# A change to a kernel

A Trainium2 kernel in Tile for eight cores. Each change is traced through the code before it is run; then its result is given, and at the end why.

## The inputs

From the reference program:

~~~python
D_MODEL = 2048
BATCH = 1
SEQ = 256
DEPTH = 2
N_MIXERS = 2
N_LAYERS_A = (DEPTH + 1) // 2
N_LAYERS_B = DEPTH // 2
CHUNK = 128
SGU_WIDTH = D_MODEL
SGU_GROUP = 128
SGU_HEADS = SGU_WIDTH // SGU_GROUP
SSM_WIDTH = D_MODEL
SSM_GROUP = 16
SSM_HEADS = SSM_WIDTH // SSM_GROUP
SSM_STATE = 64
DT_MIN = 1e-3
DT_MAX = 1e-1
FFN_HIDDEN = 5632
CONV_WIDTH = 3
EPS = 1e-6
kernel_name = 'hybrid_sgu_s5_convffn'
_first_inputs = setup_float32
~~~

The reference program's inputs, by name, type and shape, before any split over the cores:

~~~text
x: bfloat16 [1, 256, 2048]
norm_mix_g: bfloat16 [2, 2048]
norm_ffn_g: bfloat16 [2, 2048]
a_w_in: bfloat16 [1, 2048, 4096]
a_g_v: bfloat16 [1, 2048]
a_w_s: bfloat16 [1, 16, 128, 128]
a_b_s: bfloat16 [1, 16, 128]
a_w_out: bfloat16 [1, 2048, 2048]
b_w_in: bfloat16 [1, 2048, 2048]
b_a_re: bfloat16 [1, 128, 64]
b_a_im: bfloat16 [1, 128, 64]
b_log_dt: bfloat16 [1, 128]
b_b_re: bfloat16 [1, 128, 64, 16]
b_b_im: bfloat16 [1, 128, 64, 16]
b_c_re: bfloat16 [1, 128, 16, 64]
b_c_im: bfloat16 [1, 128, 16, 64]
b_d: bfloat16 [1, 2048]
b_w_glu: bfloat16 [1, 2048, 4096]
f_w_up: bfloat16 [2, 2048, 11264]
f_conv_w: bfloat16 [2, 3, 11264]
f_conv_b: bfloat16 [2, 11264]
f_w_down: bfloat16 [2, 5632, 2048]
final_g: bfloat16 [2048]
~~~

## The kernel

This version passes the check below. Parts that the changes do not touch are left out, as marked.

~~~python
import math
from concourse import mybir
import concourse.bass as bass
from concourse.masks import make_identity
BF = mybir.dt.bfloat16
F16 = mybir.dt.float16
F32 = mybir.dt.float32
I32 = mybir.dt.int32
ALU = mybir.AluOpType
ACTF = mybir.ActivationFunctionType
AX = mybir.AxisListType
ET = mybir.EngineType
# ... lines 13 to 15 left out
HID = 704
# ... lines 17 to 20 left out
def input_shard_spec():
    return {
        "a_g_v": (None, ALLAX),
        "a_w_s": (None, ALLAX, None, None),
        "a_b_s": (None, ALLAX, None),
# ... lines 26 to 37 left out
def kernel(tc, ins, outs):
    nc = tc.nc
    out = outs[0]
    V, S, P, T = nc.vector, nc.scalar, nc.gpsimd, nc.tensor
    with (
        tc.sbuf_pool(name="const", bufs=1) as cp,
        tc.sbuf_pool(name="work", bufs=2) as kp,
        tc.psum_pool(name="pmm", bufs=4) as pm,
        tc.psum_pool(name="pdn", bufs=4) as pd,
    ):
        def psm(shape, dt=F32, name="pm"):
            return pm.tile(shape, dt, name=name, tag="pm")
        def psd(shape, dt=F32, name="pd"):
            return pd.tile(shape, dt, name=name, tag="pd")
        def const(shape, dt, name):
            return cp.tile(shape, dt, name=name)
        def work(shape, dt, name, tag=None, bufs=2):
            return kp.tile(shape, dt, name=name, tag=tag or name, bufs=bufs)
        pid = nc.sync.partition_id()
        bufN = [const([128, 8, 2, 130], F16, f"bufN{h}") for h in range(4)]
        bufH = [[const([128, 8, 2, 128], BF, f"bufH{h}{s}") for s in range(3)] for h in range(2)]
        NST = 12
        gst = [const([128, 8, 1], F32, f"gst{i}") for i in range(NST)]
        shared = [*bufN, *bufH[0], *bufH[1], *gst]
# ... lines 62 to 66 left out
        idb = const([128, 128], BF, "idb")
        make_identity(nc, idb[:])
        idf = const([128, 128], F32, "idf")
        V.tensor_copy(idf[:], idb[:])
        idh = const([128, 128], F16, "idh")
        V.tensor_copy(idh[:], idb[:])
        onf = const([128, 128], F32, "onf")
        V.memset(onf[:], 1.0)
        gmd = const([128, 1], F32, "gmd")
        mhalf = const([128, 1], F32, "mhalf")
        V.memset(mhalf[:], -0.5)
        hm = [[const([128, 2, 128], BF, f"hm{h}{s}") for s in range(3)] for h in range(2)]
        for h in range(2):
            P.memset(hm[h][2][64:128, 1, :], 0.0)
        nmsg = [const([128, 2, 130], F16, f"nmsg{h}") for h in range(2)]
        P.memset(nmsg[0][:, :, 0:2], 0.0)
# ... lines 83 to 89 left out
        def carver(flat):
            at = [0]
            def carve(shape, dt):
# ... lines 93 to 100 left out
                names = "abcde"[:len(shape)]
                return a.rearrange(f"p ({' '.join(names)}) -> p {' '.join(names)}", **dict(zip(names, shape)))
            return carve
        in_upv = carver(upv[:].rearrange("p k c -> p (k c)"))
        in_dn = carver(dn[:].rearrange("p r i c -> p (r i c)"))
        pend = []
        def wload(dst, src, depth=4):
            i = nc.sync.dma_start(dst, src)
            if len(pend) >= depth:
                tc.add_manual_dep(i.ins, pend[-depth].ins.name, mybir.DependencyInfo(mybir.DependencyClass.Sync, mybir.DependencyReason.DATA), reason="paced weights")
            pend.append(i)
        kpc = lambda a: a.rearrange("(k p) c -> p k c", p=128)
        def load_up(l, depth, part=slice(0, 4)):
            wu = ins["f_w_up"]
            for dst, c0, n in ((up0[:, :, 0:256], 0, 256), (up0[:, :, 256:512], FH, 256), (upg, 256, 448), (upv, FH + 256, 448))[part]:
                for k0 in range(0, 16, 4):
                    wload(dst[:, k0:k0 + 4, :], kpc(wu[l, 128 * k0:128 * k0 + 512, bass.ds(pid * HID + c0, n)]), depth)
        def load_dn(l, depth):
            wd = ins["f_w_down"][l].rearrange("(r q) c -> q r c", r=8)
            for i in range(6):
                n = 128 if i < 5 else 64
                wload(dn[0:n, :, i, :], wd[128 * i:128 * i + n], depth)
        xin = ins["x"]
        xr = [in_upv([2048], BF) for h in range(2)]
        for h in range(2):
            nc.sync.dma_start(xr[h], xin[0, 128 * h:128 * h + 128, :])
        w_in = ins["a_w_in"]
        for c0, s0 in ((256, 2048), (0, 0)):
            for k0 in range(0, 16, 8):
                wload(wA[:, k0:k0 + 8, c0:c0 + 256], kpc(w_in[0, 128 * k0:128 * k0 + 1024, bass.ds(pid * 256 + s0, 256)]), 8)
        wload(wA[:, :, 512:768], kpc(ins["a_w_out"][0]), 8)
        gr4 = const([64, 128], BF, "gr4")
        for i, nm in enumerate(("norm_mix_g", "norm_ffn_g")):
            S.dma_start(gr4[32 * i:32 * i + 32, :], ins[nm][:].rearrange("l (k p) -> (l k) p", p=128))
        wsr = const([128, 2, 128], BF, "wsr")
# ... lines 136 to 143 stand in the diff
        P.dma_start(a3[:, 1, :], ins["b_a_im"][0].rearrange("(q e) p -> q (e p)", e=2))
        P.dma_start(ldt[:], ins["b_log_dt"][0].rearrange("(q e) -> q e", e=2))
        P.dma_start(gr[6:8, :], ins["b_d"][0, :].rearrange("(k p) -> k p", p=128))
        xsh = in_upv([2, 256], BF)
        braw = in_dn([2, 8, 16], BF)
        craw = in_dn([2, 2, 64], BF)
# ... lines 150 to 164 stand in the diff
            tc.manual_schedule(engines={ET.PE, ET.DVE, ET.Activation, ET.Pool}),
        ):
            nsem = [0]
            def allgather(dst, src, pat):
                sem = cc.sems[nsem[0]]
                nsem[0] += 1
                inc = cc.remote_dma_broadcast_einops(dst, src, remote_sem=sem, repeat=pat)
                cc.wait_inc(sem, inc, acquire=[dst])
            nst = [0]
            def gather_stat(st):
                g = gst[nst[0] % NST]
                nst[0] += 1
                allgather(g[:], st, "R p f -> S p R f")
                return g[:].rearrange("p r f -> p (r f)")
            def rsq(src, name, add_eps=True):
                if add_eps:
                    e = work([128, 1], F32, "rsqe")
                    V.tensor_scalar(e[:], src, 2048 * EPS, None, op0=ALU.add)
                    src = e[:]
                r = work([128, 1], F32, name)
                P.tensor_tensor(r[:], src, mhalf[:], op=ALU.pow)
                return r
            def bcast_cols(r, scale, pool=psd):
                dg = work([128, 128], F32, "dg", tag="m5", bufs=6)
                V.tensor_scalar(dg[:], idf[:], r, scale, op0=ALU.mult, op1=ALU.mult)
                ps = pool([128, 128], name="rb")
                T.matmul(ps[:], onf[:], dg[:], start=True, stop=True)
                return ps
            ga64 = const([64, 1], F32, "ga64")
            V.tensor_reduce(ga64[:], gr4[:], op=ALU.max, axis=AX.X, apply_absolute_value=True)
            ps = psm([1, 64])
            T.transpose(ps[:], ga64[:], idf[0:64, 0:64])
            ps16 = psm([128, 16], BF)
            T.transpose(ps16[:], gr4[0:16, :], idb[0:16, 0:16])
            g16 = const([128, 16], F32, "g16")
            V.tensor_copy(g16[:], ps16[:])
            gm1 = const([1, 4], F32, "gm1")
            V.tensor_reduce(gm1[:], ps[:].rearrange("p (g k) -> p g k", k=16), op=ALU.max, axis=AX.X)
            V.tensor_scalar(gm1[:], gm1[:], TINY, None, op0=ALU.max)
            ps = psm([128, 4])
            T.matmul(ps[:], onf[0:1, :], gm1[:], start=True, stop=True)
# ... lines 206 to 212 stand in the diff
                ss = work([128, 2], F32, "xss")
                j1 = plain(bufH[0][1])
                S.activation(j1[:, 0:1024], xr[h][:, 0:1024], ACTF.Square, accum_out=ss[:, 0:1])
                j2 = plain(bufH[0][2])
                V.scalar_tensor_tensor(j2[:, 0:1024], xr[h][:, 1024:2048], 1.0, xr[h][:, 1024:2048], op0=ALU.mult, op1=ALU.mult, accum_out=ss[:, 1:2])
                s1 = work([128, 1], F32, "xs1")
                V.scalar_tensor_tensor(s1[:], ss[:, 0:1], 2048 * EPS, ss[:, 1:2], op0=ALU.add, op1=ALU.add)
                r = rsq(s1[:], "xrr", False)
# ... lines 221 to 227 stand in the diff
                    S.activation(xn, xr[h][:, 512 * q:512 * q + 512], ACTF.Copy, scale=xsc[h][:])
                    ps = psd([128, 4, 128], F16)
# ... lines 230 to 241 stand in the diff
                for i in range(3):
                    T.transpose(ps[:, i, :], af[:, i, :], idf[0:8, 0:8])
                pr3 = const([128, 3, 8], F32, "pr3")
                V.tensor_copy(pr3[:], ps[:])
# ... lines 246 to 251 stand in the diff
                P.iota(mi32[:, 9:NM], pattern=[[8, 33]], base=-8, channel_multiplier=0)
                mul = const([128, NM], F32, "mul")
                V.tensor_copy(mul[:], mi32[:])
                MAGIC = 12582912.0
                def frac(dst, src, tmp):
                    V.tensor_scalar(tmp, src, MAGIC, None, op0=ALU.add)
                    V.tensor_scalar(tmp, tmp, -MAGIC, None, op0=ALU.add)
                    V.tensor_tensor(dst, src, tmp, op=ALU.subtract)
                sm = lambda nm: const([128, 8], F32, nm)
# ... lines 261 to 280 stand in the diff
                rotc = ang[:, 1, :, 9:NM]
                rneg = const([128, 8, 33], F32, "rneg")
                V.tensor_scalar(rneg[:], ang[:, 0, :, 9:NM], -1.0, None, op0=ALU.mult)
                rsn = (rneg[:], ang[:, 0, :, 9:NM])
                smul = const([128, 2, 8, 17], F32, "smul")
# ... lines 286 to 291 stand in the diff
                V.tensor_tensor(q1[:], li, li, op=ALU.mult)
                V.tensor_tensor(den[:], den[:], q1[:], op=ALU.add)
                V.reciprocal(den[:], den[:])
                V.tensor_scalar(am1[:], pw[:, 0, :, 1], -1.0, None, op0=ALU.add)
                V.tensor_tensor(q1[:], am1[:], lr, op=ALU.mult)
                V.tensor_tensor(q2[:], ai_, li, op=ALU.mult)
                V.tensor_tensor(q1[:], q1[:], q2[:], op=ALU.add)
                V.tensor_tensor(qr[:], q1[:], den[:], op=ALU.mult)
                V.tensor_tensor(q1[:], ai_, lr, op=ALU.mult)
# ... lines 301 to 307 stand in the diff
                V.tensor_tensor(bt[:, 0], braw[:, 0], b3(qr[:]), op=ALU.mult)
                V.tensor_tensor(bt[:, 1], braw[:, 1], b3(qi[:]), op=ALU.mult)
                V.tensor_tensor(bb[:, 0], bt[:, 0], bt[:, 1], op=ALU.subtract)
# ... lines 311 to 317 stand in the diff
                    V.tensor_reduce(mhp[:, e:e + 1], i4[:, :, e, :], op=ALU.add, axis=AX.XY)
                mpr = const([128, 4], F32, "mpr")
                V.tensor_reduce(mpr[:], idf[:].rearrange("p (q c) -> p q c", c=32), op=ALU.add, axis=AX.X)
                ce = const([128, 2, 2, 128], BF, "ce")
                ps = psm([128, 4, 128], BF)
                for ri in range(2):
                    for t in range(2):
                        cpad = work([128, 2, 64], BF, "cpad")
                        V.tensor_tensor(cpad[:], craw[:, ri, t, :].unsqueeze(1).to_broadcast([128, 2, 64]), mhp[:].unsqueeze(2).to_broadcast([128, 2, 64]), op=ALU.mult)
                        T.transpose(ps[:, 2 * ri + t, :], cpad[:].rearrange("p a b -> p (a b)"), idb[:])
                V.tensor_copy(ce[:].rearrange("p a b c -> p (a b) c"), ps[:])
                cu = in_kk([2, 8, 16], F32)
                ce5 = ce[:].rearrange("p r t (q e c) -> p r (t q) e c", e=2, c=16)
                for e in range(2):
                    for ri in range(2):
                        V.tensor_copy(cu[64 * e:64 * e + 64, ri], ce5[64 * e:64 * e + 64, ri, :, e, :])
                cen = const([128, 2, 128], BF, "cen")
                V.tensor_scalar(cen[:], ce[:, 1], -1.0, None, op0=ALU.mult)
                mhn = const([128, 2], F32, "mhn")
                V.tensor_scalar(mhn[:], mhp[:], -1.0, None, op0=ALU.mult)
                xe = const([128, 2, 8, 8, 32], BF, "xe")
                ye = const([128, 2, 8, 8, 32], BF, "ye")
                tab = xT5[:].rearrange("p r n t c -> p (r n t c)").bitcast(F32).rearrange("p (a n q c) -> p a n q c", a=2, n=8, q=8)
                def power_apply(dst, src, p0, neg):
                    bt4 = lambda a: a.unsqueeze(1).to_broadcast([128, 8, 8, 16])
                    pt4 = lambda ri: pw[:, ri, :, p0:p0 + 8].rearrange("p q n -> p n q").unsqueeze(3).to_broadcast([128, 8, 8, 16])
# ... lines 344 to 357 stand in the diff
                    for n in range(0, 8, 2):
                        ps = psm([128, 4, 128], BF)
# ... lines 360 to 366 stand in the diff
                        t = a % 2
                        xs = lambda ri: xe[:, ri, n + a // 2, 4 * t:4 * t + 4, :].rearrange("p q c -> p (q c)")
                        T.matmul(ps[:, a, :], xs(0), ce[:, 0, t, :], start=True, stop=False)
# ... lines 370 to 395 stand in the diff
            vt, vst, ut, ust = [], [], [], []
            for h in range(2):
                psv = psm([128, 256], name="psv")
                for k in range(16):
                    T.matmul(psv[:], xT[h][:, k, :], wA[:, k, 256:512], start=k == 0, stop=k == 15)
                v = in_dn([256], F32)
                S.activation(v[:], psv[:], ACTF.Gelu_apprx_tanh, scale=gmx[:, 0:1])
                st = work([128, 1], F32, "vst")
                vj = work([128, 256], F32, "vj", tag="t1k", bufs=5)
                S.activation(vj[:], v[:], ACTF.Square, accum_out=st[:])
                vst.append(gather_stat(st[:]))
# ... lines 407 to 412 stand in the diff
                u = in_dn([256], F32)
                S.activation(u[:], psu[:], ACTF.Gelu_apprx_tanh, scale=gmx[:, 0:1])
                ut.append(u)
                um = work([128, 1], F32, "um")
                V.tensor_reduce(um[:], u[:], op=ALU.max, axis=AX.X, apply_absolute_value=True)
                V.tensor_scalar(um[:], um[:], sbd[:], TINY, op0=ALU.mult, op1=ALU.max)
                ust.append(gather_stat(um[:]))
            wsT = const([128, 2, 128], BF, "wsT")
            ps = psm([128, 2, 128], BF)
            for i in range(2):
                T.transpose(ps[:, i, :], wsr[:, i, :], idb[:])
            V.tensor_copy(wsT[:], ps[:])
            P.affine_select(out=wsT[:], in_=wsT[:], pattern=[[0, 2], [1, 128]], compare_op=ALU.is_ge, fill=0.0, base=0, channel_multiplier=-1)
            for h in range(2):
                ps = psm([128, 2, 128], BF)
                for m in range(2):
# ... lines 429 to 434 stand in the diff
                vr = work([128, 256], F16, "vr", tag="m5", bufs=6)
                V.tensor_scalar(vr[:], vt[h][:], rv[:], SQD, op0=ALU.mult, op1=ALU.mult)
                bd = reduce1(nc, work, ust[h], ALU.max, "bd")
                f = work([128, 1], F32, "f")
                V.reciprocal(f[:], bd)
                V.tensor_scalar(ut[h][:], ut[h][:], f[:], US_TOP, op0=ALU.mult, op1=ALU.mult)
                ps = psm([128, 256], name="pss")
                for i in range(2):
                    T.matmul(ps[:, 128 * i:128 * i + 128], wsT[:, i, :], vr[:, 128 * i:128 * i + 128], start=True, stop=True)
                sg = work([128, 256], F32, "sg", tag="t1k", bufs=5)
                V.tensor_tensor(sg[:], ps[:], gvb[:], op=ALU.mult)
# ... lines 446 to 452 stand in the diff
                um = work([128, 2, 128], F16, "usm", tag="m5", bufs=6)
                S.copy(um[:], ps[:])
                allgather(usb[h], um[:], "R p m t -> S p R m t")
                ps = bcast_cols(bd, 1.0 / US_TOP)
# ... lines 457 to 464 stand in the diff
                T.transpose(ps[:, i, :], cwr[:, 128 * i:128 * i + 128], idb[0:16, 0:16])
            cw = const([128, 6, 2, 2, 4], F32, "cw")
            for l in range(2):
                V.tensor_copy(cw[:, :, l, :, 0:3], ps[:, :, 6 * l:6 * l + 6].rearrange("p i (v g) -> p i g v", g=2))
            V.tensor_copy(cw[:, :, :, :, 3], ps[:, :, 12:16].rearrange("p i (l g) -> p i l g", g=2))
            V.tensor_scalar(cw[:, :, :, 1, :], cw[:, :, :, 1, :], 0.5, None, op0=ALU.mult)
            for l in range(2):
                V.tensor_scalar(cw[:, :, l, :, 0:3], cw[:, :, l, :, 0:3], gmx[:, 2 * l + 1:2 * l + 2], None, op0=ALU.mult)
            cmx = const([128, 2, 4], F32, "cmx")
            for g in range(2):
                V.tensor_copy(cmx[64 * g:64 * g + 64], cw[64 * g:64 * g + 64, 5, :, g, :])
            stt, ghs = {}, {}
            def pub_stat(h, gi):
                sq = work([128, 2, 128], F32, "sq", tag="t1k", bufs=5)
                S.activation(sq[:], hres[:, h], ACTF.Square)
                ps = psd([128, 1], name="pst")
                for m in range(2):
                    T.matmul(ps[:], sq[:, m, :], onf[:, 0:1], start=m == 0, stop=m == 1)
                st = work([128, 1], F32, "hst")
                V.tensor_scalar(st[:], ps[:], 256 * EPS, None, op0=ALU.add)
                stt[h] = gather_stat(st[:])
                gh = work([128, 2, 128], F32, "gh")
                for m in range(2):
                    S.activation(gh[:, m, :], hres[:, h, m, :], ACTF.Copy, scale=gT[:, 2 * gi + m:2 * gi + m + 1])
                ghs[h] = gh
            def pub_msg(h, dst):
                r = rsq(reduce1(nc, work, stt[h], ALU.add, "hs1"), "hr", False)
                rb = bcast_cols(r[:], SQD)
                if h == 1:
                    V.tensor_copy(nmsg[1][:, :, 0:2], nmsg[0][:, :, 128:130])
                V.tensor_tensor(nmsg[h][:, :, 2:130], ghs[h][:], rb[:].unsqueeze(1).to_broadcast([128, 2, 128]), op=ALU.mult)
                allgather(dst[:], nmsg[h][:], "R p m t -> S p R m t")
            flat = lambda b: b[:].rearrange("p r m t -> p (r m) t")
            def a_out(h):
                ps = psm([128, 2, 128])
                w = usb[h].rearrange("p r m t -> p (r m) t")
                for m in range(2):
                    for k in range(16):
                        T.matmul(ps[:, m, :], wA[:, k, 512 + 128 * m:640 + 128 * m], w[:, k, :], start=k == 0, stop=k == 15)
# ... lines 504 to 509 stand in the diff
                    if i < 2:
                        wg, wv = up0[:, :, 128 * i:128 * i + 128], up0[:, :, 256 + 128 * i:384 + 128 * i]
                    else:
                        wg, wv = upg[:, :, 128 * i - 256:128 * i - 128], upv[:, :, 128 * i - 256:128 * i - 128]
                    ps = psm([128, 2, 130], name="pup")
                    for a, w in enumerate((wg, wv)):
                        for k in range(16):
                            T.matmul(ps[:, a, :], w[:, k, :], hn[:, k, :], start=k == 0, stop=k == 15)
                    zs = [(ps[:, a, :], cw[:, i, l, a, :]) for a in range(2)]
                else:
                    ps = psm([128, 130], name="pup")
                    for k in range(16):
# ... lines 522 to 546 stand in the diff
                    for m in range(2):
                        for r in range(8):
                            for i in range(2):
                                T.matmul(pss[m][:], dn[:, r, 2 * s + i, 128 * m:128 * m + 128], bufH[h][s][:, r, i, :],
                                         start=s == 0 and r == 0 and i == 0, stop=s == 2 and r == 7 and i == 1)
                for m in range(2):
                    V.tensor_tensor(hres[:, h, m, :], hres[:, h, m, :], pss[m][:], op=ALU.add)
            def ffn_down_tok(h):
                ps = psd([128, 256], name="pdt")
                for s in range(3):
                    for r in range(8):
                        for i in range(2):
# ... lines 559 to 565 stand in the diff
                for t in range(2):
                    for k in range(16):
                        T.matmul(ps[:, t, :], wA[:, k, 128 * t:128 * t + 128], hT[:, k, :], start=k == 0, stop=k == 15)
                u32 = work([128, 2, 128], F32, "u32")
                V.tensor_scalar(u32[:], ps[:], gmx[:, 2:3], None, op0=ALU.mult)
                ub = work([128, 2, 16, 8], BF, "ub", tag="m5", bufs=6)
                S.activation(ub[:].rearrange("p t k j -> p t (k j)"), ps[:], ACTF.Copy, scale=gmx[:, 2:3])
                sq = [psd([128, 2, 2, 16], name=f"sq{q}") for q in range(4)]
                for t in range(2):
                    for ri in range(2):
# ... lines 576 to 586 stand in the diff
                gg = work([128, 2, 8, 17], F32, "gg")
                if h == 0:
                    V.memset(sp[:, :, :, 0:1], 0.0)
                else:
                    V.tensor_copy(sp[:, :, :, 0:1], s5["g"][:, :, :, 16:17])
# ... lines 592 to 609 stand in the diff
            def s5_out(h):
                u32, yp, hb = s5[h]
                for t in range(2):
# ... lines 613 to 619 stand in the diff
                gy = work([128, 2, 128], BF, "gy", tag="m5", bufs=6)
                S.activation(gy[:], y[:], ACTF.Gelu_apprx_tanh)
                allgather(gyb[h], gy[:], "R p m t -> S p R m t")
            def glu(h):
                yT = gyb[h].rearrange("p r m t -> p (r m) t")
                pg = [psm([128, 2, 128], name=f"pg{gv}") for gv in range(2)]
                for gv in (1, 0):
                    for m in range(2):
                        for k in range(16):
                            c = 256 + 256 * gv + 128 * m
                            T.matmul(pg[gv][:, m, :], wA[:, k, c:c + 128], yT[:, k, :], start=k == 0, stop=k == 15)
                th = work([128, 2, 128], F32, "gth", tag="t1k", bufs=5)
                S.activation(th[:], pg[1][:], ACTF.Tanh, scale=0.5)
                fm = lambda a: a.rearrange("p m t -> p (m t)")
                V.scalar_tensor_tensor(fm(th[:]), fm(th[:]), 1.0, fm(pg[0][:]), op0=ALU.add, op1=ALU.mult)
                V.scalar_tensor_tensor(fm(hres[:, h]), fm(th[:]), 0.5, fm(hres[:, h]), op0=ALU.mult, op1=ALU.add)
            def to_tok(h):
                ps = psd([128, 2, 128], name="ptk")
                for m in range(2):
                    T.transpose(ps[:, m, :], hres[:, h, m, :], idf[:])
                S.copy(htok[:, h, :], ps[:].rearrange("p m t -> p (m t)"))
            def final(h):
                msg = work([128, 256], BF, "fmsg", tag="m5", bufs=6)
                V.tensor_copy(msg[:], htok[:, h, :])
                st = work([128, 1], F32, "fst")
                fj = work([128, 256], F32, "fj", tag="t1k", bufs=5)
                S.activation(fj[:], htok[:, h, :], ACTF.Square, accum_out=st[:])
                allgather(bufF[h], msg[:], "R p f -> S p R f")
                s1 = reduce1(nc, work, gather_stat(st[:]), ALU.add, "fs1")
# ... lines 649 to 666 stand in the diff
            load_dn(0, 3)
            wload(wA[:, :, 0:256], kpc(ins["b_w_in"][0]), 2)
            for gv in range(2):
# ... lines 670 to 678 stand in the diff
                if i == 4:
                    pub_msg(0, bufN[2])
                up_pair(0, 1, i)
            load_up(1, 2)
            s5["src"] = [bufN[2], bufN[3]]
            s5_in(0)
            ffn_down_T(1)
            load_dn(1, 2)
            pub_stat(1, 1)
            s5_out(0)
            pub_msg(1, bufN[3])
            s5_in(1)
            glu(0)
            pub_stat(0, 2)
            to_tok(0)
            s5_out(1)
            pub_msg(0, bufN[0])
# ... lines 696 to 702 stand in the diff
            for i in range(1, 6):
                up_pair(1, 0, i)
            for i in range(6):
                if i == 2:
                    ffn_down_tok(0)
                    final(0)
                up_pair(1, 1, i)
            ffn_down_tok(1)
            final(1)
def reduce1(nc, work, src, op, name):
    t = work([128, 1], mybir.dt.float32, name)
    nc.vector.tensor_reduce(t[:], src, op=op, axis=mybir.AxisListType.X)
    return t[:]
~~~

## The check

Each version is built for the chip and then run in the instruction-level simulator with its race detector on. The run must end, and the outputs must be finite and agree with the reference within bounds. A version can fail by a data race, a semaphore race, a deadlock, NaN or inf, wrong values, a read of memory that it has not written, or a refusal by the build. The simulator fills memory that was never written with NaN and refuses most reads of bytes that still belong to an earlier tile. Tile gives a tile its slot at its first write; tiles of one tag take their slots in the order in which the code first writes them, while other ready work may be reordered; a deadlock over slots is found when the kernel is built. The race detector takes semaphore waits and drains, with what follows from them, as order. Queue order serves between TensorE's matmuls and transposes, except in the row-tile case below; on another engine it does not order a compute instruction's write after an earlier compute instruction's read, whatever the distance. It also counts as data races, when nothing orders them, two engines on one PSUM bank and 32-partition quadrant, reads included; two matmuls from different row tiles of one tiling mode into one bank and quadrant; and two Pool instructions in which different Q7 cores both read or both write the same 16 partitions, the cores being counted from each operand's start partition. A wait on an engine's compute instruction covers its earlier compute instructions. Most reads of SBUF or PSUM bytes last written under another tensor's name are refused, padding included.

## Change 1, to the kernel above

~~~diff
--- before.py
+++ after.py
@@ -136,8 +136,9 @@
         S.dma_start(wsr[:], ins["a_w_s"][0].rearrange("h t s -> t h s"))
         gvb = const([128, 256], BF, "gvb")
         S.dma_start(gvb[:], ins["a_g_v"][0, :].partition_broadcast(128))
-        gr = const([10, 128], BF, "gr")
-        S.dma_start(gr[8:10, :], ins["a_b_s"][0])
+        gr = const([8, 128], BF, "gr")
+        bsr = const([2, 128], BF, "bsr")
+        S.dma_start(bsr[:], ins["a_b_s"][0])
         a3 = const([8, 2, 128], BF, "a3")
         ldt = const([8, 2], BF, "ldt")
         P.dma_start(a3[:, 0, :], ins["b_a_re"][0].rearrange("(q e) p -> q (e p)", e=2))
@@ -150,15 +151,15 @@
         cwr = const([16, 768], BF, "cwr")
         fcw, fcb = ins["f_conv_w"], ins["f_conv_b"]
         def late_loads():
-            pidp = nc.gpsimd.partition_id()
-            for i, (nm, l) in enumerate((("norm_ffn_g", 0), ("norm_mix_g", 1), ("norm_ffn_g", 1))):
-                P.dma_start(gr[2 * i:2 * i + 2, :], ins[nm][l, bass.ds(pidp * 256, 256)].rearrange("(k p) -> k p", p=128))
-            P.dma_start(xsh, xin[0, :, bass.ds(pidp * 256, 256)].rearrange("(h p) c -> p h c", p=128))
-            P.dma_start(cwr[0:12, 0:704], fcw[:].rearrange("l v (g c) -> (l v g) c", g=2)[:, bass.ds(pidp * HID, 704)])
-            P.dma_start(cwr[12:16, 0:704], fcb[:].rearrange("l (g c) -> (l g) c", g=2)[:, bass.ds(pidp * HID, 704)])
             for ri, nm in enumerate(("re", "im")):
                 P.dma_start(braw[:, ri], ins["b_b_" + nm][0].rearrange("(q e) p c -> (e p) q c", e=2))
                 P.dma_start(craw[:, ri], ins["b_c_" + nm][0].rearrange("(t g) c p -> (g c) t p", t=2))
+            pidp = nc.gpsimd.partition_id()
+            P.dma_start(xsh, xin[0, :, bass.ds(pidp * 256, 256)].rearrange("(h p) c -> p h c", p=128))
+            for i, (nm, l) in enumerate((("norm_ffn_g", 0), ("norm_mix_g", 1), ("norm_ffn_g", 1))):
+                P.dma_start(gr[2 * i:2 * i + 2, :], ins[nm][l, bass.ds(pidp * 256, 256)].rearrange("(k p) -> k p", p=128))
+            P.dma_start(cwr[0:12, 0:704], fcw[:].rearrange("l v (g c) -> (l v g) c", g=2)[:, bass.ds(pidp * HID, 704)])
+            P.dma_start(cwr[12:16, 0:704], fcb[:].rearrange("l (g c) -> (l g) c", g=2)[:, bass.ds(pidp * HID, 704)])
         load_up(0, 3, slice(0, 3))
         with (
             tc.collective(replica_groups=G8, shared_outs=[b[:] for b in shared], sems=48) as cc,
@@ -206,7 +207,7 @@
             gmx = const([128, 8], F32, "gmx")
             V.tensor_copy(gmx[:, 0:4].rearrange("p (l n) -> p n l", l=2), ps[:].rearrange("p (n l) -> p n l", n=2))
             V.reciprocal(gmx[:, 4:8], gmx[:, 0:4])
-            S.activation(gmd[:], onf[:, 0:1], ACTF.Gelu_apprx_tanh)
+            S.activation(gmd[:], onf[:, 0:1], ACTF.Exp)
             xT, xsc = [], []
             xns = [in_dn([512], F16) for _ in range(3)]
             for h in range(2):
@@ -221,7 +222,7 @@
                 rg = work([128, 1], F32, "xrg")
                 V.tensor_scalar(rg[:], r[:], gmx[:, 4:5], SQD, op0=ALU.mult, op1=ALU.mult)
                 xsc.append(rg)
-            def x_turn(h):
+            def x_turn(h, between=lambda q: None):
                 t = plain(bufH[h][0]).bitcast(F16).rearrange("p (k t) -> p k t", k=16)
                 for q in range(4):
                     xn = xns[(4 * h + q) % 3]
@@ -230,12 +231,14 @@
                     for i in range(4):
                         T.transpose(ps[:, i, :], xn[:, 128 * i:128 * i + 128], idh[:])
                     V.tensor_tensor(t[:, 4 * q:4 * q + 4, :], ps[:], g16[:, 4 * q:4 * q + 4].unsqueeze(2).to_broadcast([128, 4, 128]), op=ALU.mult)
+                    between(q)
                 xT.append(t)
+            s5 = {}
             def s5_prep():
                 xT5 = const([128, 2, 8, 2, 128], BF, "xT5")
                 kk = const([128, 8, 2, 128], BF, "kk")
                 in_kk = carver(kk[:].rearrange("p n t c -> p (n t c)"))
-                af = const([8, 3, 128], F32, "af")
+                af = in_dn([3, 128], F32)[0:8]
                 V.tensor_copy(af[:, 0:2, :], a3[:])
                 V.tensor_copy(af[:, 2, :].rearrange("q (e p) -> q e p", e=2), ldt[:].unsqueeze(2).to_broadcast([8, 2, 64]))
                 ps = psm([128, 3, 8])
@@ -246,6 +249,7 @@
                 lr, li = pr3[:, 0, :], pr3[:, 1, :]
                 dt = const([128, 8], F32, "dt")
                 S.activation(dt[:], pr3[:, 2, :], ACTF.Exp)
+                yield "dt"
                 NM = 9 + 33
                 mi32 = const([128, NM], I32, "mi32")
                 P.iota(mi32[:, 0:9], pattern=[[1, 9]], base=0, channel_multiplier=0)
@@ -261,20 +265,25 @@
                 dl, f0, tp8 = sm("dl"), sm("f0"), sm("tp8")
                 V.tensor_tensor(dl[:], dt[:], lr, op=ALU.mult)
                 V.tensor_tensor(f0[:], dt[:], li, op=ALU.mult)
+                yield "c"
                 V.tensor_scalar(f0[:], f0[:], 1.0 / (2 * math.pi), None, op0=ALU.mult)
+                yield "c"
                 frac(f0[:], f0[:], tp8[:])
+                yield "c"
                 ang = const([128, 2, 8, NM], F32, "ang")
                 tmpa = in_dn([2, 8, NM], F32)
                 V.tensor_tensor(ang[:, 0], f0[:].unsqueeze(2).to_broadcast([128, 8, NM]), mul[:].unsqueeze(1).to_broadcast([128, 8, NM]), op=ALU.mult)
+                yield "c"
                 V.tensor_scalar(ang[:, 1], ang[:, 0], 0.25, None, op0=ALU.add)
+                yield "c"
                 frac(ang[:], ang[:], tmpa)
-                yield
+                yield "c"
                 mag = const([128, 8, 9], F32, "mag")
                 V.tensor_tensor(mag[:], dl[:].unsqueeze(2).to_broadcast([128, 8, 9]), mul[:, 0:9].unsqueeze(1).to_broadcast([128, 8, 9]), op=ALU.mult)
                 S.activation(mag[:], mag[:], ACTF.Exp)
-                yield
+                yield "mag"
                 S.activation(ang[:], ang[:], ACTF.Sin, scale=6.2831850)
-                yield
+                yield "sin"
                 pw = const([128, 2, 8, 9], F32, "pw")
                 V.tensor_tensor(pw[:, 0], mag[:], ang[:, 1, :, 0:9], op=ALU.mult)
                 V.tensor_tensor(pw[:, 1], mag[:], ang[:, 0, :, 0:9], op=ALU.mult)
@@ -286,6 +295,7 @@
                 V.memset(smul[:], 0.0)
                 for ri in range(2):
                     V.tensor_copy(smul[:, ri, :, 1:17], mag[:, :, 8:9].to_broadcast([128, 8, 16]))
+                yield "pw"
                 den, am1, q1, q2, qr, qi = sm("den"), sm("am1"), sm("q1"), sm("q2"), sm("qr"), sm("qi")
                 ai_ = pw[:, 1, :, 1]
                 V.tensor_tensor(den[:], lr, lr, op=ALU.mult)
@@ -301,7 +311,7 @@
                 V.tensor_tensor(q2[:], am1[:], li, op=ALU.mult)
                 V.tensor_tensor(q1[:], q1[:], q2[:], op=ALU.subtract)
                 V.tensor_tensor(qi[:], q1[:], den[:], op=ALU.mult)
-                yield
+                yield "q"
                 bb = in_kk([2, 8, 16], F32)
                 bt = in_kk([2, 8, 16], F32)
                 b3 = lambda a: a.unsqueeze(2).to_broadcast([128, 8, 16])
@@ -311,7 +321,7 @@
                 V.tensor_tensor(bt[:, 0], braw[:, 1], b3(qr[:]), op=ALU.mult)
                 V.tensor_tensor(bt[:, 1], braw[:, 0], b3(qi[:]), op=ALU.mult)
                 V.tensor_tensor(bb[:, 1], bt[:, 0], bt[:, 1], op=ALU.add)
-                yield
+                yield "bb"
                 mhp = const([128, 2], F32, "mhp")
                 i4 = idf[:].rearrange("p (q e c) -> p q e c", e=2, c=16)
                 for e in range(2):
@@ -344,14 +354,15 @@
                     for ri in range(2):
                         ta, tb = tab[:, 0], tab[:, 1]
                         V.tensor_tensor(ta, bt4(src[:, 0]), pt4(ri), op=ALU.mult)
-                        yield
+                        yield "p"
                         V.tensor_tensor(tb, bt4(src[:, 1]), pt4(1 - ri), op=ALU.mult)
-                        yield
+                        yield "p"
                         V.tensor_tensor(ta, ta, tb, op=ALU.add if ri else ALU.subtract)
                         for e in range(2):
                             S.activation(dst[:, ri, :, :, 16 * e:16 * e + 16], ta, ACTF.Copy, scale=(mhn if neg and ri else mhp)[:, e:e + 1])
-                        yield
-                yield rotc, rsn, smul, xT5, kk, ye
+                        yield "p"
+                s5.update(zip(("rotc", "rsn", "smul", "xT5", "kk", "ye"), (rotc, rsn, smul, xT5, kk, ye)))
+                yield "ce"
                 yield from power_apply(xe, bb, 0, False)
                 yield from power_apply(ye, cu, 1, True)
                 for ri in range(2):
@@ -360,7 +371,7 @@
                         for a in range(4):
                             T.transpose(ps[:, a, :], xe[:, ri, n + a // 2, 4 * (a % 2):4 * (a % 2) + 4, :].rearrange("p q c -> p (q c)"), idb[:])
                         S.copy(xT5[:, ri, n:n + 2].rearrange("p n t c -> p (n t) c"), ps[:])
-                        yield
+                        yield "x"
                 for n in range(0, 8, 2):
                     ps = psm([128, 4, 128])
                     for a in range(4):
@@ -370,26 +381,29 @@
                         T.matmul(ps[:, a, :], xs(1), cen[:, t, :], start=False, stop=True)
                     V.tensor_tensor(kk[:, n:n + 2].rearrange("p n t (q c) -> p (n t) q c", c=32), ps[:].rearrange("p a (q c) -> p a q c", c=32),
                                     mpr[:].unsqueeze(1).unsqueeze(3).to_broadcast([128, 4, 4, 32]), op=ALU.mult)
-                    yield
+                    yield "k"
             prep = s5_prep()
             def step(n=1):
                 for _ in range(n):
                     next(prep, None)
+            def step_to(label):
+                while next(prep, label) != label:
+                    pass
+            step_to("dt")
+            x_turn(0, lambda q: step(2 if q < 3 else 0))
+            step_to("sin")
             late_loads()
-            x_turn(0)
-            ps = psm([128, 10], BF)
-            T.transpose(ps[:], gr[:], idb[0:10, 0:10])
-            gT = const([128, 10], F32, "gT")
-            V.tensor_copy(gT[:], ps[:])
-            for i in range(3):
-                V.tensor_scalar(gT[:, 2 * i:2 * i + 2], gT[:, 2 * i:2 * i + 2], gmx[:, 5 + i:6 + i], None, op0=ALU.mult)
+            ps = psm([128, 2], BF)
+            T.transpose(ps[:], bsr[:], idb[0:2, 0:2])
+            bsT = const([128, 2], F32, "bsT")
+            V.tensor_copy(bsT[:], ps[:])
             gvm = const([128, 2], F32, "gvm")
             V.tensor_reduce(gvm[:], gvb[:].rearrange("p (h d) -> p h d", h=2), op=ALU.max, axis=AX.X, apply_absolute_value=True)
             wl1 = const([128, 2], F32, "wl1")
             V.tensor_reduce(wl1[:], wsr[:], op=ALU.add, axis=AX.X, apply_absolute_value=True)
             V.scalar_tensor_tensor(wl1[:], wl1[:], 46.0, gvm[:], op0=ALU.mult, op1=ALU.mult)
             bab = const([128, 2], F32, "bab")
-            V.tensor_reduce(bab[:], gT[:, 8:10].unsqueeze(2), op=ALU.max, axis=AX.X, apply_absolute_value=True)
+            V.tensor_reduce(bab[:], bsT[:].unsqueeze(2), op=ALU.max, axis=AX.X, apply_absolute_value=True)
             V.tensor_tensor(wl1[:], wl1[:], bab[:], op=ALU.add)
             sbd = const([128, 1], F32, "sbd")
             V.tensor_reduce(sbd[:], wl1[:], op=ALU.max, axis=AX.X)
@@ -407,6 +421,9 @@
                 vt.append(v)
                 if h == 0:
                     x_turn(1)
+                    step_to("ce")
+                else:
+                    step(2)
                 psu = psm([128, 256], name="psu")
                 for k in range(16):
                     T.matmul(psu[:], xT[h][:, k, :], wA[:, k, 0:256], start=k == 0, stop=k == 15)
@@ -429,6 +446,7 @@
                     T.transpose(ps[:, m, :], xsh[:, h, 128 * m:128 * m + 128], idb[:])
                 V.tensor_copy(hres[:, h], ps[:])
             load_up(0, 3, slice(3, 4))
+            step(1)
             finv = []
             for h in range(2):
                 rv = rsq(reduce1(nc, work, vst[h], ALU.add, "vs1"), "rv")
@@ -446,7 +464,7 @@
                 us = work([128, 256], F16, "us", tag="m5", bufs=6)
                 for i in range(2):
                     sl = slice(128 * i, 128 * i + 128)
-                    V.scalar_tensor_tensor(us[:, sl], sg[:, sl], gT[:, 8 + i:9 + i], ut[h][:, sl], op0=ALU.add, op1=ALU.mult)
+                    V.scalar_tensor_tensor(us[:, sl], sg[:, sl], bsT[:, i:i + 1], ut[h][:, sl], op0=ALU.add, op1=ALU.mult)
                 ps = psm([128, 2, 128], F16, name="pst")
                 for i in range(2):
                     T.transpose(ps[:, i, :], us[:, 128 * i:128 * i + 128], idh[:])
@@ -457,8 +475,13 @@
                 fi = in_dn([128], F32)
                 S.copy(fi[:], ps[:])
                 finv.append(fi)
-            step(5)
-            rotc, rsn, smul, xT5, kk, ye = next(prep)
+                step(2)
+            ps = psm([128, 8], BF)
+            T.transpose(ps[:], gr[:], idb[0:8, 0:8])
+            gT = const([128, 8], F32, "gT")
+            V.tensor_copy(gT[:], ps[:])
+            for i in range(3):
+                V.tensor_scalar(gT[:, 2 * i:2 * i + 2], gT[:, 2 * i:2 * i + 2], gmx[:, 5 + i:6 + i], None, op0=ALU.mult)
             V.tensor_copy(cwr[:, 704:768], cwr[:, 640:704])
             ps = psm([128, 6, 16], BF)
             for i in range(6):
@@ -504,6 +527,10 @@
                 tmp = work([128, 2, 128], F32, "tmp", tag="t1k", bufs=5)
                 V.tensor_tensor(tmp[:], ps[:], finv[h].unsqueeze(1).to_broadcast([128, 2, 128]), op=ALU.mult)
                 V.tensor_tensor(hres[:, h], hres[:, h], tmp[:], op=ALU.add)
+            unfinished = []
+            def up_flush():
+                while unfinished:
+                    unfinished.pop()()
             def up_pair(l, h, i):
                 hn = flat(bufN[h])
                 if i < 5:
@@ -522,25 +549,31 @@
                         T.matmul(ps[0:64, :], upg[:, k, 384:448], hn[:, k, :], start=k == 0, stop=k == 15)
                         T.matmul(ps[64:128, :], upv[:, k, 384:448], hn[:, k, :], start=k == 0, stop=k == 15)
                     zs = [(ps[:], cmx[:, l, :])]
-                accs = []
-                for z, c in zs:
-                    acc = work([128, 128], F32, "acc", bufs=5)
+                accs = [work([128, 128], F32, "acc", bufs=6) for _ in zs]
+                for acc, (z, c) in zip(accs, zs):
                     S.activation(acc[:], z[:, 2:130], ACTF.Identity, scale=c[:, 2:3], bias=c[:, 3:4])
-                    V.scalar_tensor_tensor(acc[:], z[:, 1:129], c[:, 1:2], acc[:], op0=ALU.mult, op1=ALU.add)
-                    V.scalar_tensor_tensor(acc[:], z[:, 0:128], c[:, 0:1], acc[:], op0=ALU.mult, op1=ALU.add)
-                    accs.append(acc)
-                th = work([128, 128], F32, "th", bufs=2)
-                if i < 5:
-                    gate, val, tv, dst = accs[0][:], accs[1][:], th[:], hm[h][i // 2][:, i % 2, :]
-                else:
-                    vl = work([64, 128], F32, "vl")
-                    V.tensor_copy(vl[:], accs[0][64:128, :])
-                    gate, val, tv, dst = accs[0][0:64, :], vl[:], th[0:64, :], hm[h][2][0:64, 1, :]
+                for k in (1, 0):
+                    for acc, (z, c) in zip(accs, zs):
+                        V.scalar_tensor_tensor(acc[:], z[:, k:k + 128], c[:, k:k + 1], acc[:], op0=ALU.mult, op1=ALU.add)
+                th = work([128, 128], F32, "th", bufs=3)
+                n = 128 if i < 5 else 64
+                gate, tv = accs[0][0:n, :], th[0:n, :]
                 S.activation(tv, gate, ACTF.Tanh, scale=0.5)
-                V.scalar_tensor_tensor(tv, tv, 1.0, gate, op0=ALU.add, op1=ALU.mult)
-                V.tensor_tensor(dst, tv, val, op=ALU.mult)
-                if i % 2:
-                    allgather(bufH[h][i // 2][:], hm[h][i // 2][:], "R p m t -> S p R m t")
+                up_flush()
+                def finish():
+                    if i < 5:
+                        val = accs[1][:]
+                    else:
+                        vl = work([64, 128], F32, "vl")
+                        V.tensor_copy(vl[:], accs[0][64:128, :])
+                        val = vl[:]
+                    V.scalar_tensor_tensor(tv, tv, 1.0, gate, op0=ALU.add, op1=ALU.mult)
+                    V.tensor_tensor(hm[h][i // 2][0:n, i % 2, :], tv, val, op=ALU.mult)
+                    if i % 2:
+                        allgather(bufH[h][i // 2][:], hm[h][i // 2][:], "R p m t -> S p R m t")
+                unfinished.append(finish)
+                if i == 5:
+                    up_flush()
             def ffn_down_T(h):
                 pss = [psd([128, 128], name=f"pd{m}") for m in range(2)]
                 for s in range(3):
@@ -559,7 +592,6 @@
                             T.matmul(ps[:], bufH[h][s][:, r, i, :], dn[:, r, 2 * s + i, :],
                                      start=s == 0 and r == 0 and i == 0, stop=s == 2 and r == 7 and i == 1)
                 V.tensor_tensor(htok[:, h, :], htok[:, h, :], ps[:], op=ALU.add)
-            s5 = {}
             def s5_in(h):
                 ps = psm([128, 2, 128])
                 hT = flat(s5["src"][h])[:, :, 2:130]
@@ -576,11 +608,11 @@
                         for j in range(8):
                             for q in range(4):
                                 rr = slice(32 * q, 32 * q + 32)
-                                T.matmul(sq[q][:, ri, t, :], xT5[rr, ri, 7 - j, t, :], ub[rr, t, :, j], start=j == 0, stop=j == 7)
+                                T.matmul(sq[q][:, ri, t, :], s5["xT5"][rr, ri, 7 - j, t, :], ub[rr, t, :, j], start=j == 0, stop=j == 7)
                 yp = [psm([128, 16, 8], name=f"yp{t}") for t in range(2)]
                 for t in range(2):
                     for n in range(8):
-                        T.matmul(yp[t][:, :, n:8], kk[:, n, t, :], ub[:, t, :, 0:8 - n], start=n == 0, stop=False)
+                        T.matmul(yp[t][:, :, n:8], s5["kk"][:, n, t, :], ub[:, t, :, 0:8 - n], start=n == 0, stop=False)
                 t1 = work([128, 2, 8, 16], F32, "t1", bufs=1)
                 t2 = work([128, 2, 8, 16], F32, "t2", bufs=1)
                 sp = work([128, 2, 8, 17], F32, "sp", bufs=1)
@@ -592,18 +624,18 @@
                 c0 = 16 * h + 1
                 for q in range(4):
                     for ri in range(2):
-                        V.tensor_tensor(t1[:, ri, q::4, :], sq[q][:, ri], rotc[:, q::4, c0:c0 + 16], op=ALU.mult)
-                        V.tensor_tensor(t2[:, ri, q::4, :], sq[q][:, ri], rsn[ri][:, q::4, c0:c0 + 16], op=ALU.mult)
+                        V.tensor_tensor(t1[:, ri, q::4, :], sq[q][:, ri], s5["rotc"][:, q::4, c0:c0 + 16], op=ALU.mult)
+                        V.tensor_tensor(t2[:, ri, q::4, :], sq[q][:, ri], s5["rsn"][ri][:, q::4, c0:c0 + 16], op=ALU.mult)
                 for ri in range(2):
                     V.tensor_tensor(sp[:, ri, :, 1:17], t1[:, ri], t2[:, 1 - ri], op=ALU.add)
                 fl = lambda a: a[:].rearrange("p r q c -> p (r q c)")
-                V.tensor_tensor_scan(fl(gg), fl(smul), fl(sp), 0.0, ALU.mult, ALU.add)
+                V.tensor_tensor_scan(fl(gg), fl(s5["smul"]), fl(sp), 0.0, ALU.mult, ALU.add)
                 s5["g"] = gg
                 hb = work([128, 2, 8, 16], BF, "hb", tag="m5", bufs=6)
                 c0 = 16 * h
                 for ri in range(2):
-                    V.tensor_tensor(t1[:, ri], gg[:, ri, :, 0:16], rotc[:, :, c0:c0 + 16], op=ALU.mult)
-                    V.tensor_tensor(t2[:, ri], gg[:, ri, :, 0:16], rsn[ri][:, :, c0:c0 + 16], op=ALU.mult)
+                    V.tensor_tensor(t1[:, ri], gg[:, ri, :, 0:16], s5["rotc"][:, :, c0:c0 + 16], op=ALU.mult)
+                    V.tensor_tensor(t2[:, ri], gg[:, ri, :, 0:16], s5["rsn"][ri][:, :, c0:c0 + 16], op=ALU.mult)
                 for ri in range(2):
                     V.tensor_tensor(hb[:, ri], t1[:, ri], t2[:, 1 - ri], op=ALU.subtract)
                 s5[h] = (u32, yp, hb)
@@ -613,7 +645,7 @@
                     for j in range(8):
                         for ri in range(2):
                             for q in range(4):
-                                T.matmul(yp[t][32 * q:32 * q + 32, :, j], ye[:, ri, j, 4 * t + q, :], hb[:, ri, 4 * t + q, :], start=False, stop=j == 7 and ri == 1)
+                                T.matmul(yp[t][32 * q:32 * q + 32, :, j], s5["ye"][:, ri, j, 4 * t + q, :], hb[:, ri, 4 * t + q, :], start=False, stop=j == 7 and ri == 1)
                 y = work([128, 2, 128], F32, "y", tag="t1k", bufs=5)
                 for t in range(2):
                     V.scalar_tensor_tensor(y[:, t, :], u32[:, t, :], gT[:, 6 + t:7 + t], yp[t][:].rearrange("p k j -> p (k j)"), op0=ALU.mult, op1=ALU.add)
@@ -649,18 +681,18 @@
                 r = rsq(s1, "fr")
                 rs = work([128, 1], F32, "frs")
                 V.tensor_scalar(rs[:], r[:], SQD, None, op0=ALU.mult)
-                ot = xT5[:, h].rearrange("p n t c -> p (n t c)")
+                ot = s5["xT5"][:, h].rearrange("p n t c -> p (n t c)")
                 hff = bufF[h].rearrange("p r f -> p (r f)")
                 for q in range(4):
                     sl = slice(512 * q, 512 * q + 512)
                     V.scalar_tensor_tensor(ot[:, sl], hff[:, sl], rs[:], gfin[:, sl], op0=ALU.mult, op1=ALU.mult)
                     nc.sync.dma_start(out[0, 128 * h:128 * h + 128, sl], ot[:, sl])
+            step(2)
             for h in range(2):
                 a_out(h)
                 pub_stat(h, 0)
             step(3)
             pub_msg(0, bufN[0])
-            step(1)
             pub_msg(1, bufN[1])
             up_pair(0, 0, 0)
             P.memset(dn[64:128, :, 5, :], 0.0)
@@ -670,9 +702,9 @@
                 wload(wA[:, :, 256 + 256 * gv:512 + 256 * gv], kpc(ins["b_w_glu"][0, :, bass.ds(pid * 256 + 2048 * gv, 256)]), 2)
             for i in range(1, 6):
                 up_pair(0, 0, i)
-                step(1)
+                step(2)
             for i in range(6):
-                step(3)
+                step(2)
                 if i == 2:
                     ffn_down_T(0)
                     pub_stat(0, 1)
@@ -696,7 +728,7 @@
             glu(1)
             pub_stat(1, 2)
             to_tok(1)
-            gfin = ye[:, 0].rearrange("p a b c -> p (a b c)")
+            gfin = s5["ye"][:, 0].rearrange("p a b c -> p (a b c)")
             nc.sync.dma_start(gfin, ins["final_g"][:].partition_broadcast(128))
             up_pair(1, 0, 0)
             pub_msg(1, bufN[1])
~~~

### Trace

1. Hunks in order.
 - `gr` shrinks from 10 to 8 partitions; new `bsr` [2,128] takes `a_b_s`.
 - `late_loads` is reordered: `braw`/`craw`, then `xsh`, `gr`, `cwr`.
 - The `gmd` activation becomes Exp.
 - `x_turn` gains `between`; `s5 = {}` moves up.
 - `af` moves from a const into `dn` through `in_dn`.
 - Yields get labels, and more of them appear.
 - `s5.update` replaces the yielded tuple.
 - `step_to` is added; `late_loads` moves behind "sin"; `bsT` splits off `gT`; `gT` moves behind the `finv` loop.
 - `up_pair` defers its tail through `unfinished`; `acc` goes from 5 to 6 bufs, `th` from 2 to 3.
 - `s5_in`, `s5_out`, `final` and `gfin` read from `s5[...]`.
 - Step counts change in the main sequence.

2. Bias rows. `bsr[:]` is wholly written by one DMA of `a_b_s[0]`, two rows of 128. `T.transpose(ps[:], bsr[:], idb[0:2, 0:2])` gives a [128,2] BF output. The Trainium skill (PSUM page) says a transpose of 2-byte elements writes pairs as 4-byte words; here the count is 2, even, from the tile start, so one aligned pair. `bsT[:, i:i+1]` equals the old `gT[:, 8+i]`, which the loop over columns 0..5 never scaled. `bab` reads `bsT` in the same place. The values match.

3. `gr` and `gT`. Rows 0-5 come from `late_loads` (2*i for i=0,1,2), rows 6-7 from `b_d`; all 8 are written before `T.transpose(ps[:], gr[:], idb[0:8, 0:8])`. Readers of `gT` are `pub_stat` (columns 0..5, `gi` up to 2) and `s5_out` (`6 + t`). First use is `pub_stat(0, 0)`, after the moved block; the name is a closure variable bound by then.

4. `af` inside `dn`. Could its bytes overlap something live? The carver advances: `braw` 512 B, `craw` 512 B, three `xns` at 1024 B, `af` 3*128*4 = 1536 B, then `tmpa` 2*8*42*4 = 2688 B, `v`/`u` four times 1024 B, `fi` two times 512 B: 13,440 B. `dn` holds 8*6*256*2 = 24,576 B, since it is indexed `[.., r, i, 256 columns]`. Disjoint and within range, all under the name `dn`. `[0:8]` keeps partitions 0-7, and `af[:, 0:2, :]` and `af[:, 2, :]` are both written before the three transposes. The weight load into `dn` comes after `up_pair(0, 0, 0)`; Tile tracks these accesses through `dn`. `carve`'s own lines are left out.

5. Generator, first part. `step_to("dt")` runs to the Exp of `dt`; `a3` and `ldt` were loaded before. `x_turn(0, ...)` makes 2+2+2+0 = 6 steps. Yields after "dt": "c" after `dl`/`f0`, scale, `frac`, `ang[:,0]`, `ang[:,1]`, `frac(ang)`: six. Then `step_to("sin")` passes "mag" and stops after Sin. None of this reads `braw` or `craw`, so `late_loads` after it is early enough.

6. `step_to("ce")` in the h=0 pass runs "pw", "q", "bb", and the `ce` block. `braw` and `craw` are read here, after `late_loads` wrote them in program order, so Tile supplies the waits. The `ce` block needs one `psm` slot while `psv` is already read by the Gelu and free to go; four slots exist. `s5.update` precedes `yield "ce"`, and `s5` is created before `s5_prep` starts. The later `s5 = {}` is removed, so nothing empties the dictionary.

7. Remaining steps after "ce": 6 for `xe`, 6 for `ye`, 8 "x", 4 "k": 24. Calls: h=1 `step(2)` 2; `step(1)` 3; `finv` loop 7; `step(2)` before `a_out` 9; `step(3)` 12; five `step(2)` 22; the next loop exhausts at its first trip, 24. `s5_in(0)` follows later, so `xT5`, `kk`, `ye` are complete. `tab` is a view of `xT5`, 2048 F32, last read at step 12, and the "x" writes begin at 13. `bb` and `cu` live in `kk` (3072 of 4096 B) and are last read by step 12; `kk` is written from step 21.

8. Deferred tail. Does a pair ever lose its accumulators? Trip i=0 writes two `acc` and one `th` and appends `finish`. Trip i=1 writes two more `acc` (4 live) and a second `th`, then `up_flush()` consumes trip 0. Trip i=2 takes slots 5 and 6; trip i=3 reuses trip 0's, whose readers were issued earlier on ScalarE and VectorE. `th` has 3 slots with at most 2 live. No cycle forms. `i`, `accs`, `n`, `gate`, `tv` are locals of each call, so the closure binds properly; `k` is not used in `finish`.

9. Last trip, i=5. `up_flush()` first finishes i=4 into `hm[h][2][0:128, 0, :]`, then i=5 is appended and flushed: `vl` from partitions 64-127, output `hm[h][2][0:64, 1, :]`, then the allgather. Thus every `bufH[h]` is published before the next h starts, and `ffn_down_T(0)` at the second loop's i=2 waits on sent data. The pending entry at that point belongs to h=1, i=1, and is flushed in `up_pair(0, 1, 2)`. `ffn_down_T(1)` and `ffn_down_tok(1)` also follow an i=5 flush.

10. Cross-core writes. The allgather order changes (the `bufH[1][0]` send now follows `pub_stat(0, 1)`), but identically on all cores, and each takes its own `cc.sems[nsem[0]]`; the number of sends is unchanged. `gst` is used 4+6+2 = 12 times for 12 buffers. Layer-1 sends into `bufH` come even later, behind `bufN` data that peers publish after their layer-0 down projections. The aliases of `usb`, `gyb`, `bufF` are left out; no printed line ties them to the delayed buffers.

11. PSUM in `up_pair`: ScalarE reads both halves of `ps`, then VectorE does its passes. One tile, so Tile orders the two engines on that bank. The tap order per accumulator stays Identity, k=1, k=0, so the arithmetic is unchanged.

12. Space: `acc` +512 B, `th` +512 B, `bsr` +256 B, `bsT` about +32 B, `gT` about -32 B, `af` -1536 B. The net change is about -256 B.

13. `gmd` with Exp is a table warm-up: exp(1), finite, and no printed line reads it. Pool neighbours: `iota` covers all 128 partitions like the `pow` around it, so the core mapping agrees.

14. The riskiest new access is `finish` reading `accs` and `th` one pair late; `bufs=6`, `bufs=3` and the `if i == 5: up_flush()` line close it. Next is `af` in `dn`, closed by the byte count. No fault emerged, so a pass is forecast, with residual doubt over the lines left out.

Verdict before the run: it passes the check (chance of passing: 86 in 100).

### Result

The version passed the check.

## Why change 1 passed

A near version read memory that it had not written, or went out of bounds:

~~~text
concourse.bass_interp.WorkerFailure: Worker process crashed during simulation: 1 (exit code 1), 3 (exit code 1), 4 (exit code 1), 5 (exit code 1), 6 (exit code 1), 7 (exit code 1), 8 (exit code 1)
Worker 1 raised RuntimeError: Attempt to read data for sbuf tensor dn_161 (id: 48) accessed memory that's uninitialized
(The other workers' errors are in this exception's `raised`, and on stderr.)
~~~

From that version to this one:

~~~diff
--- before.py
+++ after.py
@@ -391,5 +391,5 @@
                     pass
             step_to("dt")
-            x_turn(0, lambda q: step(2))
+            x_turn(0, lambda q: step(2 if q < 3 else 0))
             step_to("sin")
             late_loads()
~~~

The fragile point is the generator's position when `step_to("sin")` is called. After `step_to("dt")` it yields six times "c", then "mag", then "sin". `x_turn(0, lambda q: step(2 if q < 3 else 0))` takes 2+2+2+0 = 6 steps and stops at the last "c". `step_to("sin")` then passes "mag" and stops at "sin", so `late_loads()` is issued before the code that reads `braw` and `craw`.

The near version's `step(2)` took 8 steps and had already consumed "sin". The loop `while next(prep, label) != label` then never met that label again and ended only when the generator was exhausted and `next` returned the default. The whole preparation was thus written ahead of `late_loads()`. `braw` and `craw` are `in_dn` views, which fits the message's uninitialized read of `dn_161`. The message names no instruction; the first such read is likely `V.tensor_tensor(bt[:, 0], braw[:, 0], b3(qr[:]), op=ALU.mult)`.

The deciding rule comes from the code, since a label that is yielded only once is not found again after it has been passed, and from the message, since most reads of unwritten bytes are refused.

On a chip. No chip run of this version is shown, and a pass in the simulator leaves that open.

The trace in hindsight. Step 5 decided it: it counted six "c" yields against 2+2+2+0 steps and placed `late_loads` after "sin" and before any read of `braw`. Step 6 put those reads in the stretch to "ce". The trace did not ask what `step_to` does with a label already consumed, so it missed that two more steps would drain the generator; step 14 ranked `finish` as the riskiest access instead. Steps 4 and 10 leaned on left-out lines (`carve`, and the aliases `usb`, `gyb`, `bufF`); the run shows no fault from either in the simulator. No second fault was named.

To carry over. When a generator is advanced both by counted steps and by running to a label, count the yields to show the label still lies ahead, and check that no stage already run reads what the loads issued afterwards write.
